# A change to a kernel

A Trainium2 kernel in Tile for eight cores. Each change is traced through the code before it is run; then its result is given, and at the end why.

## The inputs

From the reference program:

~~~python
D_MODEL = 1024
BATCH = 1
SEQ = 256
DEPTH = 2
DEC_BATCH = 1
DEC_SEQ = 256
PAST_LEN = 128
HA = 8
D_NOPE = 64
D_ROPE = 32
D_V = 64
D_CQ = 384
D_C = 256
ROPE_BASE = 10000.0
QB = 128
MLA_SCALE = (D_NOPE + D_ROPE) ** -0.5
HB = 8
KVB = 2
GQ = HB // KVB
HD = 64
WINDOW = 128
WB = 128
WIN_SCALE = HD ** -0.5
NUM_BUCKETS = 32
MAX_DIST = 128
N_GROUPS = 4
EPG = 8
N_EXPERTS = N_GROUPS * EPG
TOP_K = 2
D_EXPERT = 256
MOE_BLK = 256
SPLITS = [D_CQ, D_CQ + D_C, D_CQ + D_C + D_ROPE,
          D_CQ + D_C + D_ROPE + HB * HD,
          D_CQ + D_C + D_ROPE + HB * HD + KVB * HD,
          D_CQ + D_C + D_ROPE + HB * HD + 2 * KVB * HD,
          D_CQ + D_C + D_ROPE + HB * HD + 2 * KVB * HD + D_MODEL]
N_IN = SPLITS[-1] + D_MODEL
EPS = 1e-6
NEG = -1e30
kernel_name = 'hybrid_mla_wingqa_hiermoe_encoder'
_drawn_inputs = setup_float32
def setup_float32(seed: int = 0) -> dict:
    key = jax.random.key(0)
    ks = jax.random.split(key, 24)
    L, D, F, E = DEPTH, D_MODEL, D_EXPERT, N_EXPERTS
    def nrm(k, shape, scale):
        return jax.random.normal(k, shape, jnp.float32) * scale
    return {
        'x_prompt': nrm(ks[0], (BATCH, SEQ, D), 1.0),
        'x_sample': nrm(ks[1], (DEC_BATCH, DEC_SEQ, D), 1.0),
        'rel_bias': nrm(ks[2], (NUM_BUCKETS, HB), 0.5),
        'ln_mix': 1.0 + nrm(ks[3], (L, D), 0.02),
        'w_in': nrm(ks[4], (L, D, N_IN), D ** -0.5),
        'ln_cq': 1.0 + nrm(ks[5], (L, D_CQ), 0.02),
        'ln_ckv': 1.0 + nrm(ks[6], (L, D_C), 0.02),
        'w_uq': nrm(ks[7], (L, D_CQ, HA * (D_NOPE + D_ROPE)), D_CQ ** -0.5),
        'w_ukv': nrm(ks[8], (L, D_C, HA * (D_NOPE + D_V)), D_C ** -0.5),
        'w_oa': nrm(ks[9], (L, HA * D_V, D), (HA * D_V) ** -0.5),
        'sink': nrm(ks[10], (L, HB), 0.5),
        'w_ob': nrm(ks[11], (L, HB * HD, D), (HB * HD) ** -0.5),
        'w_out': nrm(ks[12], (L, D, D), D ** -0.5),
        'ln_ffn': 1.0 + nrm(ks[13], (L, D), 0.02),
        'w_gr': nrm(ks[14], (L, D, N_GROUPS), D ** -0.5),
        'b_gr': nrm(ks[15], (L, N_GROUPS), 0.01),
        'w_er': nrm(ks[16], (L, D, E), D ** -0.5),
        'b_er': nrm(ks[17], (L, E), 0.01),
        'w_gate': nrm(ks[18], (L, E, D, F), D ** -0.5),
        'w_up': nrm(ks[19], (L, E, D, F), D ** -0.5),
        'w_down': nrm(ks[20], (L, E, F, D), F ** -0.5),
        'ln_final': 1.0 + nrm(ks[21], (D,), 0.02),
    }
def setup_float32(seed=0):
    import zlib
    import numpy as np
    out = dict(_drawn_inputs(seed))
    spreads = {}
    factors = {'ln_mix': 3.139,
     'ln_cq': 4.628,
     'sink': 41.064,
     'b_gr': 11.657,
     'ln_final': 20.648,
     'b_er': 3.184}
    for name, (base, spread) in spreads.items():
        noise = np.random.default_rng([zlib.crc32(name.encode()), seed]).standard_normal(out[name].shape)
        drawn = base * np.exp(spread * noise) if base else spread * noise
        out[name] = __import__('jax').numpy.asarray(drawn.astype(out[name].dtype))
    for name, factor in factors.items():
        out[name] = (out[name] * factor).astype(out[name].dtype)
    return out
def setup_inputs():
    return {k: jnp.asarray(v).astype(jnp.bfloat16) for k, v in setup_float32(0).items()}
~~~

## The kernel

This version passes the check below. Parts that the changes do not touch are left out, as marked.

~~~python
import math
import numpy as np
import ml_dtypes
import concourse.bass as bass
import concourse.tile as tile
from concourse import mybir
from concourse.kernels.custom_comms.mesh import tile_mesh_allgather_device, tile_mesh_alltoall_device
BF = mybir.dt.bfloat16
HF = mybir.dt.float16
F32 = mybir.dt.float32
I32 = mybir.dt.int32
ALU = mybir.AluOpType
ACTF = mybir.ActivationFunctionType
AX = mybir.AxisListType
CORES = [list(range(8))]
ALLAX = ("core_a", "core_b", "hbm")
L = 2
EPS = 1e-6
MLA_SCALE = 96 ** -0.5
SLOT = 64
BIG = 4096.0
NEG = -1e30
C_CQ, C_CKV, C_KR, C_QB, C_KB, C_VB, C_GA, C_GB = 0, 384, 640, 672, 1184, 1312, 1440, 2464
def input_shard_spec():
    return {
        "x_prompt": (None, ("core_b", "hbm"), None),
        "x_sample": (None, ("core_b", "hbm"), None),
        "w_gate": (None, ALLAX, None, None),
        "w_up": (None, ALLAX, None, None),
        "w_down": (None, ALLAX, None, None),
    }
def bc(ap, axis, n):
    shp = list(ap.shape)
    shp[axis] = n
    return ap.broadcast_to(shp)
def _bucket(rel):
    n = np.abs(rel)
    nf = np.maximum(n, 1).astype(np.float32)
    v = np.log(nf / np.float32(8)) / np.float32(math.log(16.0)) * np.float32(8)
    large = np.minimum(8 + v.astype(np.int32), 15)
    return np.where(rel > 0, 16, 0) + np.where(n < 8, n, large)
def _tables():
    rel = np.arange(-255, 257)
    oh = np.zeros((33, 512), np.float32)
    oh[_bucket(rel), np.arange(512)] = 8.0
    oh[:32][:, np.abs(rel) > 128] = 0.0
    oh[32] = np.where(np.abs(rel) > 128, NEG, 0.0)
# ... lines 48 to 50 left out
    cs = np.zeros((4, 32, 2, 64), np.float32)
# ... lines 52 to 70 left out
def kernel(tc, ins, outs):
    nc = tc.nc
    PE, V, S, G, SY = nc.tensor, nc.vector, nc.scalar, nc.gpsimd, nc.sync
# ... lines 74 to 79 left out
    iota_d = nc.inline_tensor(np.ascontiguousarray(cst_np[:, 384:448]), name="c_iota")
    bias_d = nc.dram_tensor("bias_scratch", [8, 320], BF)
# ... lines 82 to 85 left out
    with ExitStack() as es:
        cpool = es.enter_context(tc.sbuf_pool(name="const", bufs=1))
# ... lines 88 to 91 left out
        def bank(shape, dt=F32, name="bank"):
            return pp.tile(shape, dt, name=name, tag="bank")
        xa = ap.tile([64, 2, 1024], BF, name="xa", tag="t4", bufs=6)
        SY.dma_start(out=xa[:, 0, :], in_=ins["x_prompt"][0])
        SY.dma_start(out=xa[:, 1, :], in_=ins["x_sample"][0])
        cst = cpool.tile([128, 384], HF, name="cst")
        S.dma_start(out=cst[:], in_=cst_d[:, :])
        sel = cpool.tile([64, 2, 64], BF, name="sel")
        S.dma_start(out=sel[:], in_=sel_d[bass.ds(ps4 * 64, 64), :].rearrange("p (a b) -> p a b", a=2))
        gv = cpool.tile([64, 128], BF, name="gv")
        V.memset(gv[:], 0.0)
        S.dma_start(out=gv[0:16, :], in_=ins["ln_mix"].rearrange("l (k p) -> (l k) p", p=128))
        S.dma_start(out=gv[16:32, :], in_=ins["ln_ffn"].rearrange("l (k p) -> (l k) p", p=128))
        S.dma_start(out=gv[32:40, :], in_=ins["ln_final"].rearrange("(k p) -> k p", p=128))
        S.dma_start(out=gv[40:46, :], in_=ins["ln_cq"].rearrange("l (k p) -> (l k) p", p=128))
        S.dma_start(out=gv[46:50, :], in_=ins["ln_ckv"].rearrange("l (k p) -> (l k) p", p=128))
        oht = cpool.tile([33, 320], BF, name="oht")
        S.dma_start(out=oht[:], in_=oh_d[:, bass.ds(192 - pb * 64, 320)])
        rb = cpool.tile([33, 8], BF, name="rb")
        V.memset(rb[32:33, :], 1.0)
        S.dma_start(out=rb[0:32, :], in_=ins["rel_bias"][:, :])
        cs = cpool.tile([96, 2, 64], F32, name="cs")
        S.dma_start(out=cs[64:96], in_=cs_d[bass.ds(pb * 32, 32), :].rearrange("p (a b) -> p a b", a=2))
        sink = cpool.tile([128, 2, 4], BF, name="sink")
# ... lines 116 to 120 left out
        cstb = cpool.tile([128, 128], BF, name="cstb")
        V.tensor_copy(cstb[:], cst[:, 0:128])
        identb = cstb[:]
        id32 = cpool.tile([128, 128], F32, name="id32")
        V.tensor_copy(id32[:], cst[:, 0:128])
        flipb = cpool.tile([128, 128], BF, name="flipb")
# ... lines 127 to 129 left out
        ones = cpool.tile([128, 128], BF, name="ones")
        V.memset(ones[:], 1.0)
        one32 = cpool.tile([128, 128], F32, name="one32")
        V.memset(one32[:], 1.0)
        sink8 = cpool.tile([128, 2, 4], F32, name="sink8")
        V.tensor_scalar(sink8[:], sink[:], 8.0, None, ALU.mult)
        gps = bank([128, 64], BF)
        PE.transpose(gps[:], gv[:], identb[0:64, 0:64])
        gain = cpool.tile([128, 50], F32, name="gain")
        V.tensor_scalar(gain[:, 0:40], gps[:, 0:40], 32.0, None, ALU.mult)
        V.tensor_scalar(gain[:, 40:46], gps[:, 40:46], 384 ** 0.5, None, ALU.mult)
        V.tensor_scalar(gain[:, 46:50], gps[:, 46:50], 16.0, None, ALU.mult)
        x = ap.tile([128, 8, 64], F32, name="x", tag="x", bufs=2)
# ... lines 143 to 147 left out
        bps = bank([8, 320])
        PE.matmul(bps[:], lhsT=rb[:], rhs=oht[:], start=True, stop=True)
        bsb = cpool.tile([8, 320], BF, name="bsb")
        V.tensor_copy(bsb[:], bps[:])
        S.dma_start(out=bias_d[:, :], in_=bsb[:])
        biasf = ap.tile([128, 4, 256], BF, name="biasf", tag="t2", bufs=5)
        for i in range(2):
            src = bias_d[4 * i:4 * i + 4, :]
            srcap = bass.AP(tensor=src.tensor, offset=4 * i * 320, ap=[[1, 64], [320, 4], [1, 256]])
            S.dma_start(out=biasf[64 * i:64 * i + 64], in_=srcap)
        bias = cpool.tile([128, 4, 256], BF, name="bias")
        for jp in range(2):
            fps = bank([128, 2, 256])
            PE.matmul(fps[:], lhsT=flipb[:], rhs=biasf[:, 2 * jp:2 * jp + 2, :], start=True, stop=True)
            V.tensor_copy(bias[:, 2 * jp:2 * jp + 2, :], fps[:])
        iota = cpool.tile([128, 64], F32, name="iota")
        S.dma_start(out=iota[:], in_=iota_d[:, :])
        brow = cpool.tile([1, 2, 36], BF, name="brow")
        for l in range(L):
            S.dma_start(out=brow[:, l, 0:4], in_=ins["b_gr"][l:l + 1, :])
            S.dma_start(out=brow[:, l, 4:36], in_=ins["b_er"][l:l + 1, :])
        wr = cpool.tile([128, 2, 8, 36], BF, name="wr")
        for l in range(L):
            S.dma_start(out=wr[:, l, :, 0:4], in_=ins["w_gr"][l].rearrange("(k p) e -> p k e", p=128))
            S.dma_start(out=wr[:, l, :, 4:36], in_=ins["w_er"][l].rearrange("(k p) e -> p k e", p=128))
        def fnorm(src, K, g0, nfeat, out):
            sq = ap.tile([128, K, 64], F32, name="sq", tag="sq")
            S.activation(sq[:], src, ACTF.Square)
            xg = ap.tile([128, K, 64], F32, name="xg", tag="t2", bufs=5)
            for k in range(K):
                V.tensor_scalar(xg[:, k, :], src[:, k, :], gain[:, g0 + k:g0 + k + 1], None, ALU.mult)
            ss = bank([64, 1])
            for k in range(K):
                PE.matmul(ss[:], lhsT=sq[:, k, :], rhs=one32[:, 0:1], start=(k == 0), stop=(k == K - 1))
            nt = ap.tile([64, 4], F32, name="nt", tag="nt", bufs=2)
            sv, y, t = nt[:, 0:1], nt[:, 1:2], nt[:, 2:3]
            V.tensor_scalar(sv, ss[:], nfeat * EPS, None, ALU.add)
            V.tensor_scalar(t.bitcast(I32), sv.bitcast(I32), 1, None, ALU.logical_shift_right)
            V.tensor_scalar(y.bitcast(I32), t.bitcast(I32), -1, 0x5F3759DF, ALU.mult, ALU.add)
            for _ in range(3):
                V.tensor_scalar(t, y, y, sv, ALU.mult, ALU.mult)
                V.tensor_scalar(t, t, -0.5, 1.5, ALU.mult, ALU.add)
                V.tensor_tensor(y, y, t, ALU.mult)
            dg = ap.tile([64, 64], F32, name="dg", tag="dg", bufs=2)
            V.tensor_scalar(dg[:], id32[0:64, 0:64], y, None, ALU.mult)
            rs_ = bank([128, 1, 64])
            PE.matmul(rs_[:, 0, :], lhsT=one32[0:64, :], rhs=dg[:], start=True, stop=True)
            V.tensor_tensor(out, xg[:], bc(rs_[:], 1, K), ALU.mult)
        def hilo(src, shape, tag, p=slice(0, 128), **kw):
            hi = ap.tile(shape, HF, name=tag + "_hi", tag=tag + "_hi", **kw)
            lo = ap.tile(shape, HF, name=tag + "_lo", tag=tag + "_lo", **kw)
            S.copy(hi[p], src)
            V.tensor_tensor(lo[p], src, hi[p], ALU.subtract)
            return hi, lo
        for l in range(L):
            win = ins["w_in"][l].rearrange("(k p) n -> p k n", p=128)
            wz = wpool.tile([128, 8, 1440], BF, name="wz")
            for a, b, n in ((C_CKV, C_QB, 2), (C_KB, C_GA, 2), (0, C_CKV, 2), (C_QB, C_KB, 4)):
                for i in range(n):
                    c = slice(8 // n * i, 8 // n * (i + 1))
                    SY.dma_start(out=wz[:, c, a:b], in_=win[:, c, a:b])
            wuq = wpool.tile([128, 3, 768], BF, name="wuq")
            for i in range(3):
                SY.dma_start(out=wuq[:, i], in_=ins["w_uq"][l][128 * i:128 * i + 128, :])
            wukv = wpool.tile([128, 2, 1024], BF, name="wukv")
            for i in range(2):
                SY.dma_start(out=wukv[:, i], in_=ins["w_ukv"][l][128 * i:128 * i + 128, :])
            wgs = []
            for gi in range(3):
                wgt = mpool.tile([128, 6144], BF, name="wm")
                wgs.append(wgt)
            wgv = [wgs[gi][:].rearrange("p (k n) -> p k n", n=2048) for gi in range(3)]
            for k in range(8):
                for i in range(2):
                    SY.dma_start(out=wgv[k // 3][:, k % 3, 1024 * i:1024 * i + 1024], in_=win[:, k, C_GA + 1024 * i:C_GA + 1024 * i + 1024])
            woa = wpool.tile([128, 4, 1024], BF, name="woa")
            for i in range(4):
                SY.dma_start(out=woa[:, i], in_=ins["w_oa"][l][128 * i:128 * i + 128, :])
            wob = wpool.tile([128, 4, 1024], BF, name="wob")
            for i in range(2):
                wobv = ins["w_ob"][l][256 * i:256 * i + 256, :].rearrange("(j p) n -> p j n", p=64)
                for j in range(2):
                    SY.dma_start(out=wob[64 * i:64 * i + 64, 2 * j:2 * j + 2], in_=wobv[:, 2 * j:2 * j + 2])
            wout = wpool.tile([128, 8, 1024], BF, name="wout")
            for i in range(8):
                SY.dma_start(out=wout[:, i], in_=ins["w_out"][l][128 * i:128 * i + 128, :])
            ew = []
            for e in range(4):
                wme = mpool.tile([128, 6144], BF, name="wm")
                wgu = wme[:, 0:4096].rearrange("p (k n) -> p k n", k=8)
                wdn = wme[:, 4096:6144].rearrange("p (k n) -> p k n", k=2)
                for i in range(2):
                    c = slice(4 * i, 4 * i + 4)
                    SY.dma_start(out=wgu[:, c, 0:256], in_=ins["w_gate"][l, e].rearrange("(k p) n -> p k n", p=128)[:, c])
                    SY.dma_start(out=wgu[:, c, 256:512], in_=ins["w_up"][l, e].rearrange("(k p) n -> p k n", p=128)[:, c])
                for i in range(2):
                    SY.dma_start(out=wdn[:, i], in_=ins["w_down"][l, e][128 * i:128 * i + 128, :])
                ew.append((wgu, wdn))
            wkr = wpool.tile([128, 8, 32], BF, name="wkr")
            G.tensor_copy(wkr[:, :, 0:16], wz[:, :, C_KR + 16:C_KR + 32])
            G.tensor_copy(wkr[:, :, 16:32], wz[:, :, C_KR:C_KR + 16])
            wqr = wpool.tile([128, 3, 8, 32], BF, name="wqr")
# ... lines 250 to 253 left out
            hf32 = ap.tile([128, 8, 64], F32, name="hf32", tag="t2", bufs=5)
            fnorm(x[:], 8, 8 * l, 1024, hf32[:])
            h = ap.tile([128, 8, 64], HF, name="h", tag="h", bufs=2)
            hl = ap.tile([128, 8, 64], HF, name="hl", tag="hl")
            S.copy(h[:], hf32[:])
            V.tensor_tensor(hl[:], hf32[:], h[:], ALU.subtract)
            def zmm(out, a, b):
                for k in range(8):
                    PE.matmul(out, lhsT=wz[:, k, a:b], rhs=h[:, k, :], start=(k == 0), stop=False)
                    PE.matmul(out, lhsT=wz[:, k, a:b], rhs=hl[:, k, :], start=False, stop=(k == 7))
            kvs = ap.tile([128, 9, 64], HF, name="kvs", tag="kvs")
# ... lines 265 to 276 left out
            ckf = ap.tile([128, 2, 64], F32, name="ckf", tag="ckf")
            fnorm(ckv[:], 2, 46 + 2 * l, 256, ckf[:])
            S.copy(kvs[:, 0:2, :], ckf[:])
            V.tensor_tensor(kvs[:, 7:9, :], ckf[:], kvs[:, 0:2, :], ALU.subtract)
            S.copy(kvs[:, 2:4, :], kvb[:])
            V.tensor_tensor(kvs[:, 5:7, :], kvb[:], kvs[:, 2:4, :], ALU.subtract)
            krt = ap.tile([96, 2, 64], F32, name="krt", tag="krt")
            V.tensor_tensor(krt[64:96], kr[64:96], cs[64:96], ALU.mult)
            V.tensor_tensor(krt[64:96, 0, :], krt[64:96, 0, :], krt[64:96, 1, :], ALU.add)
            V.tensor_copy(kvs[64:96, 4, :], krt[64:96, 0, :])
            V.tensor_tensor(kvs[96:128, 4, :], krt[64:96, 0, :], kvs[64:96, 4, :], ALU.subtract)
            kvall = ap.tile([128, 8, 576], HF, name="kvall", tag="s8", bufs=1)
# ... lines 289 to 292 left out
            cqf = ap.tile([128, 3, 64], F32, name="cqf", tag="cqf")
            fnorm(cq[:], 3, 40 + 3 * l, 384, cqf[:])
# ... lines 295 to 302 left out
            qbs = ap.tile([128, 4, 64], HF, name="qbs", tag="qbs")
            S.copy(qbs[:], qb[:])
            qbl = ap.tile([128, 4, 64], HF, name="qbl", tag="qbl")
            V.tensor_tensor(qbl[:], qb[:], qbs[:], ALU.subtract)
# ... lines 307 to 316 left out
            qt1 = ap.tile([96, 2, 8, 64], F32, name="qt1", tag="t4", bufs=6)
# ... lines 318 to 324 left out
            gt = ap.tile([128, 2, 8, 64], F32, name="gt", tag="t4", bufs=6)
            for m in range(2):
# ... lines 327 to 332 left out
                S.activation(gt[:, m], gp[:], ACTF.Tanh, scale=0.5)
            kvv = kvall[:].rearrange("p r (s t) -> p r s t", s=9)
            kv = ap.tile([128, 9, 4, 64], HF, name="kv", tag="kv")
            for sl in range(9):
                V.tensor_copy(kv[:, sl], kvv[:, bass.ds(ps4 * 4, 4), sl, :])
            kT = ap.tile([96, 8, 256], HF, name="kT", tag="t4", bufs=6)
            kTl = ap.tile([96, 8, 256], HF, name="kTl", tag="t4", bufs=6)
# ... lines 340 to 350 left out
            va = ap.tile([128, 2, 2, 512], HF, name="va", tag="va")
# ... lines 352 to 363 left out
            vb = ap.tile([128, 2, 2, 128], HF, name="vb", tag="vb")
            V.tensor_copy(vb[:], vbp[:])
            oT = []
            for br in (1, 0):
                P = ap.tile([128, 4, 256], F32, name="P", tag="t4", bufs=6)
                mx = ap.tile([128, 4], F32, name="mx", tag="mx", bufs=2)
                nm = ap.tile([128, 4], F32, name="nm", tag="nm", bufs=2)
                den = ap.tile([128, 4], F32, name="den", tag="den", bufs=2)
# ... lines 372 to 401 left out
                if br == 1:
                    ds_ = ap.tile([128, 4], F32, name="ds_", tag="ds_")
# ... lines 404 to 409 left out
                PT = ap.tile([128, 2, 2, 4, 128], HF, name="PT", tag="t4", bufs=6)
# ... lines 411 to 427 left out
            mt = ap.tile([128, 2, 8, 64], F32, name="mt", tag="t4", bufs=6)
# ... lines 429 to 442 left out
            x1 = ap.tile([128, 8, 64], F32, name="x1", tag="x", bufs=2)
            V.scalar_tensor_tensor(x1[:], xo[:], 0.5, x[:], ALU.mult, ALU.add)
            h2f = ap.tile([128, 8, 64], F32, name="h2f", tag="t2", bufs=5)
            fnorm(x1[:], 8, 16 + 8 * l, 1024, h2f[:])
            h2 = ap.tile([128, 8, 2, 64], HF, name="h2", tag="t2", bufs=5)
            h2l = ap.tile([128, 8, 2, 64], HF, name="h2l", tag="t2", bufs=5)
# ... lines 449 to 455 left out
            htok = ap.tile([128, 512], HF, name="htok", tag="htok")
            V.tensor_copy(htok[:], htp[:].rearrange("p k c -> p (k c)"))
            h2all = ap.tile([128, 8, 512], HF, name="h2all", tag="r8", bufs=1)
            tile_mesh_allgather_device(tc, h2all[:], htok[:], "R p f -> S p R f", replica_groups=CORES, stream="m")
            lg = bank([128, 36])
            PE.matmul(lg[:], lhsT=ones[0:1, :], rhs=brow[:, l, :], start=True, stop=False)
            for q, hx in enumerate((h2, h2l)):
                for k in range(8):
                    PE.matmul(lg[:], lhsT=hx[:, k].rearrange("p c t -> p (c t)"), rhs=wr[:, l, k, :], start=False, stop=(q == 1 and k == 7))
            lgs = ap.tile([128, 36], F32, name="lgs", tag="lgs")
            V.tensor_copy(lgs[:], lg[:])
            st = ap.tile([128, 16], F32, name="st", tag="st")
            m8 = ap.tile([128, 8], F32, name="m8", tag="m8")
            gm = ap.tile([128, 4], F32, name="gm", tag="gm")
            em = ap.tile([128, 32], F32, name="em", tag="em")
            pe_ = ap.tile([128, 32], F32, name="pe_", tag="pe_")
            ge = ap.tile([128, 4], F32, name="ge", tag="ge")
# ... lines 473 to 480 left out
            gt_ = ap.tile([128, 32], F32, name="gt_", tag="gt_")
# ... lines 482 to 484 left out
            gout = ap.tile([128, 8, 4], F32, name="gout", tag="gout")
            V.tensor_scalar(gout[:].rearrange("p r e -> p (r e)"), gt_[:], st[:, 6:7], None, ALU.mult)
            gin = ap.tile([128, 8, 4], F32, name="gin", tag="gin")
            tile_mesh_alltoall_device(tc, gin[:], gout[:], replica_groups=CORES, stream="g")
            mask = ap.tile([128, 8, 4], HF, name="mask", tag="mask")
            V.tensor_scalar(mask[:], gin[:], 0.0, None, ALU.is_gt)
            gb = ap.tile([128, 8, 4], HF, name="gb", tag="gb")
# ... lines 492 to 496 left out
            posm = ap.tile([128, 8, 4], F32, name="posm", tag="posm")
            V.scalar_tensor_tensor(posm[:], mask[:], -BIG, pos[:], ALU.mult, ALU.add)
            oh = ap.tile([128, 8, 4, 64], HF, name="oh", tag="t4", bufs=6)
# ... lines 500 to 505 left out
            xe = ap.tile([128, 8, 256], HF, name="xe", tag="t4", bufs=6)
# ... lines 507 to 520 left out
            gsb = ap.tile([128, 2], F32, name="gsb", tag="gsb")
# ... lines 522 to 527 left out
            ohT = ap.tile([128, 2, 512], HF, name="ohT", tag="t2", bufs=5)
            V.tensor_copy(ohT[:], otp[:].rearrange("p a r t -> p a (r t)"))
            y = ap.tile([128, 2, 1024], HF, name="y", tag="t4", bufs=6)
            for pr in range(2):
                hm = ap.tile([128, 2, 2, 64], HF, name="hm", tag="hm", bufs=2)
                for i in range(2):
# ... lines 534 to 539 left out
                    th = ap.tile([128, 2, 64], F32, name="th", tag="th", bufs=2)
# ... lines 541 to 552 left out
            ms = ap.tile([128, 8, 8, 64], HF, name="ms", tag="s8", bufs=1)
# ... lines 554 to 561 left out
            mr = ap.tile([128, 8, 512], HF, name="mr", tag="r8", bufs=1)
# ... lines 563 to 566 left out
            x2 = ap.tile([128, 8, 64], F32, name="x2", tag="x", bufs=2)
            V.tensor_tensor(x2[:].rearrange("p k t -> p (k t)"), rs[:], x1[:].rearrange("p k t -> p (k t)"), ALU.add)
            x = x2
        hf = ap.tile([128, 8, 64], BF, name="hf", tag="h", bufs=2)
        fnorm(x[:], 8, 32, 1024, hf[:])
        ftp = bank([128, 4, 128], BF)
        for k in range(8):
            PE.transpose(ftp[64 * (k // 4):64 * (k // 4) + 64, k % 4, :], hf[:, k, :], identb)
        ft = ap.tile([128, 512], BF, name="ft", tag="htok")
        V.tensor_copy(ft[:], ftp[:].rearrange("p k c -> p (k c)"))
        fall = ap.tile([128, 8, 512], BF, name="fall", tag="r8", bufs=1)
        tile_mesh_allgather_device(tc, fall[:], ft[:], "R p f -> S p R f", replica_groups=CORES, stream="m")
        for s in range(2):
            ov = outs[s][0].rearrange("(r t) f -> t r f", t=64)
            for hfv in range(2):
                (SY if hfv else S).dma_start(out=ov[:, :, 512 * hfv:512 * hfv + 512], in_=fall[64 * hfv:64 * hfv + 64, 4 * s:4 * s + 4, :])
~~~

## The check

Each version is built for the chip and then run in the instruction-level simulator with its race detector on. The run must end, and the outputs must be finite and agree with the reference within bounds. A version can fail by a data race, a semaphore race, a deadlock, NaN or inf, wrong values, a read of memory that it has not written, or a refusal by the build. The simulator fills memory that was never written with NaN and refuses most reads of bytes that still belong to an earlier tile. Tile gives a tile its slot at its first write; tiles of one tag take their slots in the order in which the code first writes them, while other ready work may be reordered; a deadlock over slots is found when the kernel is built.

## Change 1, to the kernel above

~~~diff
--- before.py
+++ after.py
@@ -89,9 +89,15 @@
         mpool = es.enter_context(tc.sbuf_pool(name="wm", bufs=4))
         ap = es.enter_context(tc.sbuf_pool(name="act", bufs=1))
         pp = es.enter_context(tc.psum_pool(name="ps", bufs=8))
+        inflight = []
+        def wload(out, in_):
+            d = SY.dma_start(out=out, in_=in_)
+            if len(inflight) >= 4:
+                tc.add_manual_dep(d.ins, inflight[-4].name, mybir.DependencyInfo(mybir.DependencyClass.Sync, mybir.DependencyReason.DATA), reason="load window")
+            inflight.append(d.ins)
         def bank(shape, dt=F32, name="bank"):
             return pp.tile(shape, dt, name=name, tag="bank")
-        xa = ap.tile([64, 2, 1024], BF, name="xa", tag="t4", bufs=6)
+        xa = ap.tile([64, 2, 1024], BF, name="xa", tag="t4", bufs=5)
         SY.dma_start(out=xa[:, 0, :], in_=ins["x_prompt"][0])
         SY.dma_start(out=xa[:, 1, :], in_=ins["x_sample"][0])
         cst = cpool.tile([128, 384], HF, name="cst")
@@ -101,10 +107,10 @@
         gv = cpool.tile([64, 128], BF, name="gv")
         V.memset(gv[:], 0.0)
         S.dma_start(out=gv[0:16, :], in_=ins["ln_mix"].rearrange("l (k p) -> (l k) p", p=128))
-        S.dma_start(out=gv[16:32, :], in_=ins["ln_ffn"].rearrange("l (k p) -> (l k) p", p=128))
-        S.dma_start(out=gv[32:40, :], in_=ins["ln_final"].rearrange("(k p) -> k p", p=128))
-        S.dma_start(out=gv[40:46, :], in_=ins["ln_cq"].rearrange("l (k p) -> (l k) p", p=128))
-        S.dma_start(out=gv[46:50, :], in_=ins["ln_ckv"].rearrange("l (k p) -> (l k) p", p=128))
+        S.dma_start(out=gv[16:22, :], in_=ins["ln_cq"].rearrange("l (k p) -> (l k) p", p=128))
+        S.dma_start(out=gv[22:26, :], in_=ins["ln_ckv"].rearrange("l (k p) -> (l k) p", p=128))
+        SY.dma_start(out=gv[32:48, :], in_=ins["ln_ffn"].rearrange("l (k p) -> (l k) p", p=128))
+        SY.dma_start(out=gv[48:56, :], in_=ins["ln_final"].rearrange("(k p) -> k p", p=128))
         oht = cpool.tile([33, 320], BF, name="oht")
         S.dma_start(out=oht[:], in_=oh_d[:, bass.ds(192 - pb * 64, 320)])
         rb = cpool.tile([33, 8], BF, name="rb")
@@ -135,64 +141,53 @@
         V.tensor_scalar(sink8[:], sink[:], 8.0, None, ALU.mult)
         gps = bank([128, 64], BF)
         PE.transpose(gps[:], gv[:], identb[0:64, 0:64])
-        gain = cpool.tile([128, 50], F32, name="gain")
-        V.tensor_scalar(gain[:, 0:40], gps[:, 0:40], 32.0, None, ALU.mult)
-        V.tensor_scalar(gain[:, 40:46], gps[:, 40:46], 384 ** 0.5, None, ALU.mult)
-        V.tensor_scalar(gain[:, 46:50], gps[:, 46:50], 16.0, None, ALU.mult)
+        gain = cpool.tile([128, 64], F32, name="gain")
+        V.tensor_copy(gain[:], gps[:])
         x = ap.tile([128, 8, 64], F32, name="x", tag="x", bufs=2)
         xps = bank([128, 8, 64])
         for k in range(8):
             for m in range(2):
                 PE.matmul(xps[:, k, :], lhsT=xa[:, m, k * 128:(k + 1) * 128], rhs=sel[:, m, :], start=(m == 0), stop=(m == 1))
         V.tensor_copy(x[:], xps[:])
-        bps = bank([8, 320])
-        PE.matmul(bps[:], lhsT=rb[:], rhs=oht[:], start=True, stop=True)
-        bsb = cpool.tile([8, 320], BF, name="bsb")
-        V.tensor_copy(bsb[:], bps[:])
-        S.dma_start(out=bias_d[:, :], in_=bsb[:])
-        biasf = ap.tile([128, 4, 256], BF, name="biasf", tag="t2", bufs=5)
-        for i in range(2):
-            src = bias_d[4 * i:4 * i + 4, :]
-            srcap = bass.AP(tensor=src.tensor, offset=4 * i * 320, ap=[[1, 64], [320, 4], [1, 256]])
-            S.dma_start(out=biasf[64 * i:64 * i + 64], in_=srcap)
-        bias = cpool.tile([128, 4, 256], BF, name="bias")
-        for jp in range(2):
-            fps = bank([128, 2, 256])
-            PE.matmul(fps[:], lhsT=flipb[:], rhs=biasf[:, 2 * jp:2 * jp + 2, :], start=True, stop=True)
-            V.tensor_copy(bias[:, 2 * jp:2 * jp + 2, :], fps[:])
-        iota = cpool.tile([128, 64], F32, name="iota")
-        S.dma_start(out=iota[:], in_=iota_d[:, :])
-        brow = cpool.tile([1, 2, 36], BF, name="brow")
-        for l in range(L):
-            S.dma_start(out=brow[:, l, 0:4], in_=ins["b_gr"][l:l + 1, :])
-            S.dma_start(out=brow[:, l, 4:36], in_=ins["b_er"][l:l + 1, :])
-        wr = cpool.tile([128, 2, 8, 36], BF, name="wr")
-        for l in range(L):
-            S.dma_start(out=wr[:, l, :, 0:4], in_=ins["w_gr"][l].rearrange("(k p) e -> p k e", p=128))
-            S.dma_start(out=wr[:, l, :, 4:36], in_=ins["w_er"][l].rearrange("(k p) e -> p k e", p=128))
-        def fnorm(src, K, g0, nfeat, out):
-            sq = ap.tile([128, K, 64], F32, name="sq", tag="sq")
-            S.activation(sq[:], src, ACTF.Square)
+        mhalf = cpool.tile([128, 1], F32, name="mhalf")
+        V.memset(mhalf[:], -0.5)
+        def gained(src, K, g0, dup=False):
             xg = ap.tile([128, K, 64], F32, name="xg", tag="t2", bufs=5)
+            V.tensor_tensor(xg[:], src, bc(gain[:, g0:g0 + K].rearrange("p (k o) -> p k o", o=1), 2, 64), ALU.mult)
+            return xg
+        def rstd_of(src, K, nfeat, M=64, newton=False):
+            dt_ = BF if K == 8 else F32
+            sq = ap.tile([128, K, M // 64, 64], dt_, name="sq", tag="sq")
+            S.activation(sq[:, :, 0, :], src, ACTF.Square)
+            if M == 128:
+                V.tensor_copy(sq[:, :, 1, :], sq[:, :, 0, :])
+            one = (ones if K == 8 else one32)[:, 0:1]
+            ss = bank([M, 1])
             for k in range(K):
-                V.tensor_scalar(xg[:, k, :], src[:, k, :], gain[:, g0 + k:g0 + k + 1], None, ALU.mult)
-            ss = bank([64, 1])
-            for k in range(K):
-                PE.matmul(ss[:], lhsT=sq[:, k, :], rhs=one32[:, 0:1], start=(k == 0), stop=(k == K - 1))
-            nt = ap.tile([64, 4], F32, name="nt", tag="nt", bufs=2)
+                PE.matmul(ss[:], lhsT=sq[:, k].rearrange("p c t -> p (c t)"), rhs=one, start=(k == 0), stop=(k == K - 1))
+            nt = ap.tile([M, 4], F32, name="nt", tag="nt", bufs=4)
             sv, y, t = nt[:, 0:1], nt[:, 1:2], nt[:, 2:3]
-            V.tensor_scalar(sv, ss[:], nfeat * EPS, None, ALU.add)
+            V.tensor_scalar(sv, ss[:], 1.0 / nfeat, EPS, ALU.mult, ALU.add)
+            if not newton:
+                G.tensor_tensor(y, sv, mhalf[0:M, :], ALU.pow)
+                return y
             V.tensor_scalar(t.bitcast(I32), sv.bitcast(I32), 1, None, ALU.logical_shift_right)
             V.tensor_scalar(y.bitcast(I32), t.bitcast(I32), -1, 0x5F3759DF, ALU.mult, ALU.add)
             for _ in range(3):
                 V.tensor_scalar(t, y, y, sv, ALU.mult, ALU.mult)
                 V.tensor_scalar(t, t, -0.5, 1.5, ALU.mult, ALU.add)
                 V.tensor_tensor(y, y, t, ALU.mult)
+            return y
+        def spread(y):
             dg = ap.tile([64, 64], F32, name="dg", tag="dg", bufs=2)
             V.tensor_scalar(dg[:], id32[0:64, 0:64], y, None, ALU.mult)
             rs_ = bank([128, 1, 64])
             PE.matmul(rs_[:, 0, :], lhsT=one32[0:64, :], rhs=dg[:], start=True, stop=True)
-            V.tensor_tensor(out, xg[:], bc(rs_[:], 1, K), ALU.mult)
+            return rs_
+        def fnorm(src, K, g0, nfeat, out, newton=False):
+            y = rstd_of(src, K, nfeat, newton=newton)
+            xg = gained(src, K, g0)
+            V.tensor_tensor(out, xg[:], bc(spread(y)[:], 1, K), ALU.mult)
         def hilo(src, shape, tag, p=slice(0, 128), **kw):
             hi = ap.tile(shape, HF, name=tag + "_hi", tag=tag + "_hi", **kw)
             lo = ap.tile(shape, HF, name=tag + "_lo", tag=tag + "_lo", **kw)
@@ -205,13 +200,43 @@
             for a, b, n in ((C_CKV, C_QB, 2), (C_KB, C_GA, 2), (0, C_CKV, 2), (C_QB, C_KB, 4)):
                 for i in range(n):
                     c = slice(8 // n * i, 8 // n * (i + 1))
-                    SY.dma_start(out=wz[:, c, a:b], in_=win[:, c, a:b])
+                    wload(out=wz[:, c, a:b], in_=win[:, c, a:b])
+            if l == 0:
+                bps = bank([8, 320])
+                PE.matmul(bps[:], lhsT=rb[:], rhs=oht[:], start=True, stop=True)
+                bsb = cpool.tile([8, 320], BF, name="bsb")
+                V.tensor_copy(bsb[:], bps[:])
+                SY.dma_start(out=bias_d[:, :], in_=bsb[:])
+                biasf = ap.tile([128, 4, 256], BF, name="biasf", tag="t2", bufs=5)
+                for i in range(2):
+                    src = bias_d[4 * i:4 * i + 4, :]
+                    srcap = bass.AP(tensor=src.tensor, offset=4 * i * 320, ap=[[1, 64], [320, 4], [1, 256]])
+                    SY.dma_start(out=biasf[64 * i:64 * i + 64], in_=srcap)
+                bias = cpool.tile([128, 4, 256], BF, name="bias")
+                for jp in range(2):
+                    fps = bank([128, 2, 256])
+                    PE.matmul(fps[:], lhsT=flipb[:], rhs=biasf[:, 2 * jp:2 * jp + 2, :], start=True, stop=True)
+                    V.tensor_copy(bias[:, 2 * jp:2 * jp + 2, :], fps[:])
+                iota = cpool.tile([128, 64], F32, name="iota")
+                SY.dma_start(out=iota[:], in_=iota_d[:, :])
+                brow = cpool.tile([1, 2, 36], BF, name="brow")
+                for lz in range(L):
+                    SY.dma_start(out=brow[:, lz, 0:4], in_=ins["b_gr"][lz:lz + 1, :])
+                    SY.dma_start(out=brow[:, lz, 4:36], in_=ins["b_er"][lz:lz + 1, :])
+                wr = cpool.tile([128, 2, 8, 36], BF, name="wr")
+                for lz in range(L):
+                    SY.dma_start(out=wr[:, lz, :, 0:4], in_=ins["w_gr"][lz].rearrange("(k p) e -> p k e", p=128))
+                    SY.dma_start(out=wr[:, lz, :, 4:36], in_=ins["w_er"][lz].rearrange("(k p) e -> p k e", p=128))
+                bps2 = bank([128, 2, 36])
+                PE.matmul(bps2[:], lhsT=ones[0:1, :], rhs=brow[:], start=True, stop=True)
+                browb = cpool.tile([128, 2, 36], F32, name="browb")
+                V.tensor_copy(browb[:], bps2[:])
             wuq = wpool.tile([128, 3, 768], BF, name="wuq")
             for i in range(3):
-                SY.dma_start(out=wuq[:, i], in_=ins["w_uq"][l][128 * i:128 * i + 128, :])
+                wload(out=wuq[:, i], in_=ins["w_uq"][l][128 * i:128 * i + 128, :])
             wukv = wpool.tile([128, 2, 1024], BF, name="wukv")
             for i in range(2):
-                SY.dma_start(out=wukv[:, i], in_=ins["w_ukv"][l][128 * i:128 * i + 128, :])
+                wload(out=wukv[:, i], in_=ins["w_ukv"][l][128 * i:128 * i + 128, :])
             wgs = []
             for gi in range(3):
                 wgt = mpool.tile([128, 6144], BF, name="wm")
@@ -219,18 +244,18 @@
             wgv = [wgs[gi][:].rearrange("p (k n) -> p k n", n=2048) for gi in range(3)]
             for k in range(8):
                 for i in range(2):
-                    SY.dma_start(out=wgv[k // 3][:, k % 3, 1024 * i:1024 * i + 1024], in_=win[:, k, C_GA + 1024 * i:C_GA + 1024 * i + 1024])
+                    wload(out=wgv[k // 3][:, k % 3, 1024 * i:1024 * i + 1024], in_=win[:, k, C_GA + 1024 * i:C_GA + 1024 * i + 1024])
             woa = wpool.tile([128, 4, 1024], BF, name="woa")
             for i in range(4):
-                SY.dma_start(out=woa[:, i], in_=ins["w_oa"][l][128 * i:128 * i + 128, :])
+                wload(out=woa[:, i], in_=ins["w_oa"][l][128 * i:128 * i + 128, :])
             wob = wpool.tile([128, 4, 1024], BF, name="wob")
             for i in range(2):
                 wobv = ins["w_ob"][l][256 * i:256 * i + 256, :].rearrange("(j p) n -> p j n", p=64)
                 for j in range(2):
-                    SY.dma_start(out=wob[64 * i:64 * i + 64, 2 * j:2 * j + 2], in_=wobv[:, 2 * j:2 * j + 2])
+                    wload(out=wob[64 * i:64 * i + 64, 2 * j:2 * j + 2], in_=wobv[:, 2 * j:2 * j + 2])
             wout = wpool.tile([128, 8, 1024], BF, name="wout")
             for i in range(8):
-                SY.dma_start(out=wout[:, i], in_=ins["w_out"][l][128 * i:128 * i + 128, :])
+                wload(out=wout[:, i], in_=ins["w_out"][l][128 * i:128 * i + 128, :])
             ew = []
             for e in range(4):
                 wme = mpool.tile([128, 6144], BF, name="wm")
@@ -238,10 +263,10 @@
                 wdn = wme[:, 4096:6144].rearrange("p (k n) -> p k n", k=2)
                 for i in range(2):
                     c = slice(4 * i, 4 * i + 4)
-                    SY.dma_start(out=wgu[:, c, 0:256], in_=ins["w_gate"][l, e].rearrange("(k p) n -> p k n", p=128)[:, c])
-                    SY.dma_start(out=wgu[:, c, 256:512], in_=ins["w_up"][l, e].rearrange("(k p) n -> p k n", p=128)[:, c])
+                    wload(out=wgu[:, c, 0:256], in_=ins["w_gate"][l, e].rearrange("(k p) n -> p k n", p=128)[:, c])
+                    wload(out=wgu[:, c, 256:512], in_=ins["w_up"][l, e].rearrange("(k p) n -> p k n", p=128)[:, c])
                 for i in range(2):
-                    SY.dma_start(out=wdn[:, i], in_=ins["w_down"][l, e][128 * i:128 * i + 128, :])
+                    wload(out=wdn[:, i], in_=ins["w_down"][l, e][128 * i:128 * i + 128, :])
                 ew.append((wgu, wdn))
             wkr = wpool.tile([128, 8, 32], BF, name="wkr")
             G.tensor_copy(wkr[:, :, 0:16], wz[:, :, C_KR + 16:C_KR + 32])
@@ -251,12 +276,16 @@
             for kt in range(3):
                 G.tensor_copy(wqr[:, kt, :, 0:16], wuqv[:, kt, :, 80:96])
                 G.tensor_copy(wqr[:, kt, :, 16:32], wuqv[:, kt, :, 64:80])
-            hf32 = ap.tile([128, 8, 64], F32, name="hf32", tag="t2", bufs=5)
-            fnorm(x[:], 8, 8 * l, 1024, hf32[:])
+            hg = gained(x[:], 8, 8 * l)
             h = ap.tile([128, 8, 64], HF, name="h", tag="h", bufs=2)
             hl = ap.tile([128, 8, 64], HF, name="hl", tag="hl")
-            S.copy(h[:], hf32[:])
-            V.tensor_tensor(hl[:], hf32[:], h[:], ALU.subtract)
+            S.copy(h[:], hg[:])
+            V.tensor_tensor(hl[:], hg[:], h[:], ALU.subtract)
+            rp = spread(rstd_of(x[:], 8, 1024))
+            rbc = ap.tile([128, 1, 64], F32, name="rbc", tag="rbc")
+            V.tensor_copy(rbc[:], rp[:])
+            csr = ap.tile([96, 2, 64], F32, name="csr", tag="csr")
+            V.tensor_tensor(csr[64:96], cs[64:96], bc(rbc[64:96], 1, 2), ALU.mult)
             def zmm(out, a, b):
                 for k in range(8):
                     PE.matmul(out, lhsT=wz[:, k, a:b], rhs=h[:, k, :], start=(k == 0), stop=False)
@@ -275,13 +304,17 @@
             zmm(kvb[:, 0, :], C_KB, C_KB + 128)
             zmm(kvb[:, 1, :], C_VB, C_VB + 128)
             ckf = ap.tile([128, 2, 64], F32, name="ckf", tag="ckf")
-            fnorm(ckv[:], 2, 46 + 2 * l, 256, ckf[:])
+            ckz = ap.tile([128, 2, 64], F32, name="ckz", tag="ckz")
+            V.tensor_tensor(ckz[:], ckv[:], bc(rbc[:], 1, 2), ALU.mult)
+            fnorm(ckz[:], 2, 22 + 2 * l, 256, ckf[:])
             S.copy(kvs[:, 0:2, :], ckf[:])
             V.tensor_tensor(kvs[:, 7:9, :], ckf[:], kvs[:, 0:2, :], ALU.subtract)
-            S.copy(kvs[:, 2:4, :], kvb[:])
-            V.tensor_tensor(kvs[:, 5:7, :], kvb[:], kvs[:, 2:4, :], ALU.subtract)
+            kbz = ap.tile([128, 2, 64], F32, name="kbz", tag="kbz")
+            V.tensor_tensor(kbz[:], kvb[:], bc(rbc[:], 1, 2), ALU.mult)
+            S.copy(kvs[:, 2:4, :], kbz[:])
+            V.tensor_tensor(kvs[:, 5:7, :], kbz[:], kvs[:, 2:4, :], ALU.subtract)
             krt = ap.tile([96, 2, 64], F32, name="krt", tag="krt")
-            V.tensor_tensor(krt[64:96], kr[64:96], cs[64:96], ALU.mult)
+            V.tensor_tensor(krt[64:96], kr[64:96], csr[64:96], ALU.mult)
             V.tensor_tensor(krt[64:96, 0, :], krt[64:96, 0, :], krt[64:96, 1, :], ALU.add)
             V.tensor_copy(kvs[64:96, 4, :], krt[64:96, 0, :])
             V.tensor_tensor(kvs[96:128, 4, :], krt[64:96, 0, :], kvs[64:96, 4, :], ALU.subtract)
@@ -291,7 +324,9 @@
             for j in range(3):
                 zmm(cq[:, j, :], 128 * j, 128 * j + 128)
             cqf = ap.tile([128, 3, 64], F32, name="cqf", tag="cqf")
-            fnorm(cq[:], 3, 40 + 3 * l, 384, cqf[:])
+            cqz = ap.tile([128, 3, 64], F32, name="cqz", tag="cqz")
+            V.tensor_tensor(cqz[:], cq[:], bc(rbc[:], 1, 3), ALU.mult)
+            fnorm(cqz[:], 3, 16 + 3 * l, 384, cqf[:], newton=True)
             cqn, cql = hilo(cqf[:], [128, 3, 64], "cqn")
             qb = bank([128, 4, 64])
             wzq = wz[:, :, C_QB:C_KB].rearrange("p k (i j c) -> p k j i c", i=2, j=4)
@@ -301,9 +336,11 @@
                         PE.matmul(qb[64 * i:64 * i + 64, j, :], lhsT=wzq[:, k, j, i, :], rhs=h[:, k, :], start=(k == 0), stop=False)
                         PE.matmul(qb[64 * i:64 * i + 64, j, :], lhsT=wzq[:, k, j, i, :], rhs=hl[:, k, :], start=False, stop=(k == 7))
             qbs = ap.tile([128, 4, 64], HF, name="qbs", tag="qbs")
-            S.copy(qbs[:], qb[:])
+            qbz = ap.tile([128, 4, 64], F32, name="qbz", tag="qbz")
+            V.tensor_tensor(qbz[:], qb[:], bc(rbc[:], 1, 4), ALU.mult)
+            S.copy(qbs[:], qbz[:])
             qbl = ap.tile([128, 4, 64], HF, name="qbl", tag="qbl")
-            V.tensor_tensor(qbl[:], qb[:], qbs[:], ALU.subtract)
+            V.tensor_tensor(qbl[:], qbz[:], qbs[:], ALU.subtract)
             qp = bank([96, 8, 64])
             qr = bank([96, 8, 64])
             for hh in range(8):
@@ -314,7 +351,7 @@
                     PE.matmul(qr[64:96, hh, :], lhsT=wqr[:, kt, hh, :], rhs=cqn[:, kt, :], start=(kt == 0), stop=False)
                     PE.matmul(qr[64:96, hh, :], lhsT=wqr[:, kt, hh, :], rhs=cql[:, kt, :], start=False, stop=(kt == 2))
             qT, qTl = hilo(qp[0:64], [96, 8, 64], "qT", slice(0, 64))
-            qt1 = ap.tile([96, 2, 8, 64], F32, name="qt1", tag="t4", bufs=6)
+            qt1 = ap.tile([96, 2, 8, 64], F32, name="qt1", tag="t4", bufs=5)
             cosb = bc(cs[64:96, 0:1, :], 1, 8)
             sinb = bc(cs[64:96, 1:2, :], 1, 8)
             V.tensor_tensor(qt1[64:96, 0], qp[64:96], cosb, ALU.mult)
@@ -322,7 +359,7 @@
             V.tensor_tensor(qt1[64:96, 0], qt1[64:96, 0], qt1[64:96, 1], ALU.add)
             S.copy(qT[64:96], qt1[64:96, 0])
             V.tensor_tensor(qTl[64:96], qt1[64:96, 0], qT[64:96], ALU.subtract)
-            gt = ap.tile([128, 2, 8, 64], F32, name="gt", tag="t4", bufs=6)
+            gt = ap.tile([128, 2, 8, 64], F32, name="gt", tag="t4", bufs=5)
             for m in range(2):
                 gp = bank([128, 8, 64])
                 for d in range(8):
@@ -330,13 +367,14 @@
                         w = wgv[k // 3][:, k % 3, 1024 * m + 128 * d:1024 * m + 128 * d + 128]
                         PE.matmul(gp[:, d, :], lhsT=w, rhs=h[:, k, :], start=(k == 0), stop=False)
                         PE.matmul(gp[:, d, :], lhsT=w, rhs=hl[:, k, :], start=False, stop=(k == 7))
-                S.activation(gt[:, m], gp[:], ACTF.Tanh, scale=0.5)
+                V.tensor_tensor(gt[:, m], gp[:], bc(rbc[:], 1, 8), ALU.mult)
+                S.activation(gt[:, m], gt[:, m], ACTF.Tanh, scale=0.5)
             kvv = kvall[:].rearrange("p r (s t) -> p r s t", s=9)
             kv = ap.tile([128, 9, 4, 64], HF, name="kv", tag="kv")
             for sl in range(9):
                 V.tensor_copy(kv[:, sl], kvv[:, bass.ds(ps4 * 4, 4), sl, :])
-            kT = ap.tile([96, 8, 256], HF, name="kT", tag="t4", bufs=6)
-            kTl = ap.tile([96, 8, 256], HF, name="kTl", tag="t4", bufs=6)
+            kT = ap.tile([96, 8, 256], HF, name="kT", tag="t4", bufs=5)
+            kTl = ap.tile([96, 8, 256], HF, name="kTl", tag="t4", bufs=5)
             for hp in range(4):
                 kp = bank([64, 2, 256])
                 for i in range(2):
@@ -365,7 +403,7 @@
             V.tensor_copy(vb[:], vbp[:])
             oT = []
             for br in (1, 0):
-                P = ap.tile([128, 4, 256], F32, name="P", tag="t4", bufs=6)
+                P = ap.tile([128, 4, 256], F32, name="P", tag="t4", bufs=5)
                 mx = ap.tile([128, 4], F32, name="mx", tag="mx", bufs=2)
                 nm = ap.tile([128, 4], F32, name="nm", tag="nm", bufs=2)
                 den = ap.tile([128, 4], F32, name="den", tag="den", bufs=2)
@@ -407,7 +445,7 @@
                 V.reciprocal(den[:], den[:])
                 for j in range(4):
                     V.tensor_scalar(P[:, j, :], P[:, j, :], den[:, j:j + 1], None, ALU.mult)
-                PT = ap.tile([128, 2, 2, 4, 128], HF, name="PT", tag="t4", bufs=6)
+                PT = ap.tile([128, 2, 2, 4, 128], HF, name="PT", tag="t4", bufs=5)
                 for kt in range(2):
                     ptp = bank([128, 4, 128])
                     for j in range(4):
@@ -425,7 +463,7 @@
                                 PE.matmul(op[c, j, :], lhsT=lhs, rhs=PT[:, u, kt, j, c], start=(kt == 0 and n == 0), stop=(kt == 1 and n == 2))
                 oT.append(hilo(op[:], [128, 4, 64], "o", bufs=2))
             ob, oa = oT
-            mt = ap.tile([128, 2, 8, 64], F32, name="mt", tag="t4", bufs=6)
+            mt = ap.tile([128, 2, 8, 64], F32, name="mt", tag="t4", bufs=5)
             for m, (w, o) in enumerate(((woa, oa), (wob, ob))):
                 yp = bank([128, 8, 64])
                 for d in range(8):
@@ -442,8 +480,8 @@
                         PE.matmul(xo[:, d, :], lhsT=wout[:, k, 128 * d:128 * d + 128], rhs=mg[q][:, k, :], start=(k == 0 and q == 0), stop=(k == 7 and q == 1))
             x1 = ap.tile([128, 8, 64], F32, name="x1", tag="x", bufs=2)
             V.scalar_tensor_tensor(x1[:], xo[:], 0.5, x[:], ALU.mult, ALU.add)
-            h2f = ap.tile([128, 8, 64], F32, name="h2f", tag="t2", bufs=5)
-            fnorm(x1[:], 8, 16 + 8 * l, 1024, h2f[:])
+            h2f = gained(x1[:], 8, 32 + 8 * l)
+            ry = rstd_of(x1[:], 8, 1024, M=128)
             h2 = ap.tile([128, 8, 2, 64], HF, name="h2", tag="t2", bufs=5)
             h2l = ap.tile([128, 8, 2, 64], HF, name="h2l", tag="t2", bufs=5)
             S.copy(h2[:, :, 0, :], h2f[:])
@@ -454,16 +492,15 @@
             for k in range(8):
                 PE.transpose(htp[64 * (k // 4):64 * (k // 4) + 64, k % 4, :], h2[:, k, 0, :], ident)
             htok = ap.tile([128, 512], HF, name="htok", tag="htok")
-            V.tensor_copy(htok[:], htp[:].rearrange("p k c -> p (k c)"))
+            V.tensor_scalar(htok[:], htp[:].rearrange("p k c -> p (k c)"), ry, None, ALU.mult)
             h2all = ap.tile([128, 8, 512], HF, name="h2all", tag="r8", bufs=1)
             tile_mesh_allgather_device(tc, h2all[:], htok[:], "R p f -> S p R f", replica_groups=CORES, stream="m")
             lg = bank([128, 36])
-            PE.matmul(lg[:], lhsT=ones[0:1, :], rhs=brow[:, l, :], start=True, stop=False)
             for q, hx in enumerate((h2, h2l)):
                 for k in range(8):
-                    PE.matmul(lg[:], lhsT=hx[:, k].rearrange("p c t -> p (c t)"), rhs=wr[:, l, k, :], start=False, stop=(q == 1 and k == 7))
+                    PE.matmul(lg[:], lhsT=hx[:, k].rearrange("p c t -> p (c t)"), rhs=wr[:, l, k, :], start=(q == 0 and k == 0), stop=(q == 1 and k == 7))
             lgs = ap.tile([128, 36], F32, name="lgs", tag="lgs")
-            V.tensor_copy(lgs[:], lg[:])
+            V.scalar_tensor_tensor(lgs[:], lg[:], ry, browb[:, l, :], ALU.mult, ALU.add)
             st = ap.tile([128, 16], F32, name="st", tag="st")
             m8 = ap.tile([128, 8], F32, name="m8", tag="m8")
             gm = ap.tile([128, 4], F32, name="gm", tag="gm")
@@ -496,14 +533,14 @@
                 PE.matmul(pos[:, sft:8, :], lhsT=ones[0:64, :], rhs=mask[0:64, 0:8 - sft, :], start=False, stop=(sft == 7))
             posm = ap.tile([128, 8, 4], F32, name="posm", tag="posm")
             V.scalar_tensor_tensor(posm[:], mask[:], -BIG, pos[:], ALU.mult, ALU.add)
-            oh = ap.tile([128, 8, 4, 64], HF, name="oh", tag="t4", bufs=6)
+            oh = ap.tile([128, 8, 4, 64], HF, name="oh", tag="t4", bufs=5)
             V.tensor_tensor(
                 oh[:].rearrange("p r e s -> p (r e) s"),
                 bc(posm[:].rearrange("p r (e o) -> p (r e) o", o=1), 2, 64),
                 bc(iota[:].rearrange("p (o s) -> p o s", o=1), 1, 32),
                 ALU.is_equal,
             )
-            xe = ap.tile([128, 8, 256], HF, name="xe", tag="t4", bufs=6)
+            xe = ap.tile([128, 8, 256], HF, name="xe", tag="t4", bufs=5)
             for kk in range(2):
                 xg = [bank([128, 2, 256]) for _ in range(2)]
                 for k2 in range(2):
@@ -527,7 +564,7 @@
                     PE.transpose(otp[:, pr, r, :], oh[0:64, r, 2 * pr:2 * pr + 2, :].rearrange("p e s -> p (e s)"), ident[0:64, 0:64])
             ohT = ap.tile([128, 2, 512], HF, name="ohT", tag="t2", bufs=5)
             V.tensor_copy(ohT[:], otp[:].rearrange("p a r t -> p a (r t)"))
-            y = ap.tile([128, 2, 1024], HF, name="y", tag="t4", bufs=6)
+            y = ap.tile([128, 2, 1024], HF, name="y", tag="t4", bufs=5)
             for pr in range(2):
                 hm = ap.tile([128, 2, 2, 64], HF, name="hm", tag="hm", bufs=2)
                 for i in range(2):
@@ -568,7 +605,7 @@
             V.tensor_tensor(x2[:].rearrange("p k t -> p (k t)"), rs[:], x1[:].rearrange("p k t -> p (k t)"), ALU.add)
             x = x2
         hf = ap.tile([128, 8, 64], BF, name="hf", tag="h", bufs=2)
-        fnorm(x[:], 8, 32, 1024, hf[:])
+        fnorm(x[:], 8, 48, 1024, hf[:])
         ftp = bank([128, 4, 128], BF)
         for k in range(8):
             PE.transpose(ftp[64 * (k // 4):64 * (k // 4) + 64, k % 4, :], hf[:, k, :], identb)
~~~

### Trace

1. The diff, in order.
- `wload`: each load from the fifth gets a Sync dependency naming `inflight[-4]`.
- Tag `t4`: 6 slots become 5.
- `gv` rows move, two loads go to `SY`; `gain` is 64 columns, unscaled.
- The bias, `iota`, `brow` and `wr` set-up moves into `l == 0` on `SY`; `browb` is new.
- `fnorm` splits into `gained`, `rstd_of` (bf16 squares for K=8, power on `G`) and `spread`; `nt` gets 4 slots.
- `h` holds `x*gain` without the norm; `rbc`, `csr`, `ckz`, `kbz`, `cqz`, `qbz` apply it later.
- Gates: `V` multiplies into `gt`, then Tanh runs in place.
- FFN: `ry` scales `htok` and the logits; the router bias is added after the matmuls.

2. Gain rows. `ln_mix` 0:16, `ln_cq` 16:22, `ln_ckv` 22:26, `ln_ffn` 32:48, `ln_final` 48:56. Reads at l=0 and l=1: mix 0:8 and 8:16; cq 16:19 and 19:22; ckv 22:24 and 24:26; ffn 32:40 and 40:48; final 48:56. All agree. Rows 26:32 and 56:64 hold `V.memset(gv[:], 0.0)`, so the 64-column `V.tensor_copy(gain[:], gps[:])` reads only written values.

3. Scale. Before, the gain was times sqrt(n) and the root was of `ss + n*EPS`. Now the gain is plain and `sv = ss/n + EPS`. Since sqrt(n)/sqrt(ss + n*EPS) = 1/sqrt(ss/n + EPS), the two are equal for 1024, 256 and 384.

4. Can the delayed norm miss a consumer? The projections from `h` are `ckv`, `kvb`, `kr`, `cq`, `qb` and the gates. They are multiplied through `ckz`, `kbz`, `csr`, `cqz`, `qbz` and the `gt` multiply. The factor is per token, the tokens lie on the free axis, and `rbc` is [128,1,64] from an all-ones matmul against diag(y), so it holds the token factor on every partition. `kr` times `csr` covers both cosine and sine terms before their add. No printed consumer is missed.

5. The FFN side. `h2` is unscaled. `htp` has partition 64*(k//4)+t, so a [128,1] scale must repeat 64 tokens twice. `rstd_of(..., M=128)` writes `sq[:, :, 1, :]` from `sq[:, :, 0, :]`, and lhsT `sq[:, k]` flattened is 128 columns, so `ss` is [128,1] in exactly that layout. The logits use lhsT (c t), the same layout, and `lgs = lg*ry + browb[:, l, :]`, so the bias stays unscaled. The first logits matmul now carries `start=(q == 0 and k == 0)`, replacing the removed bias matmul's start. `browb` is ones times `brow` in fp32, written at l=0 and held in the const pool.

6. Is the bf16 square too coarse? Rounding is at most 2^-9 relative per term; over 1024 independent terms the mean moves by under about 1e-4 and the root by half that. The sums stay fp32 in PSUM. A common factor on a token's logits leaves their order alone except against the bias, so a flip in routing needs a near tie. `h` and `hl` still carry the fp16 pair, and x times a gain near 3 is far below fp16's limit. The low-rank norms keep fp32 squares. This is a small residual risk, not a fault.

7. Operand legality. `G.tensor_tensor(y, sv, mhalf[0:M, :], ALU.pow)` has SBUF operands only, so the Trainium skill's rule that GpSimd cannot touch PSUM holds; `sv` is first evacuated by `V`. The skill does not say whether pow is offered there; `sv` is positive, so the power is finite. The new `V` products have at most one PSUM input each, among them `ckv`, `kvb`, `cq`, `qb`, `gp`, `htp` and `lg`. `csr[64:96]` has its two SBUF inputs in the same quadrant.

8. Can five `t4` slots deadlock? First-write order: `xa`, then `qt1`, `gt`, `kT`, `kTl`, P1, PT1, P0, PT0, `mt`, `oh`, `xe`, `y`. `xa` is dead after the transposes into `x`. `qt1` is dead once `qT` is made, which needs no later `t4` tile. At PT1 the live ones are `gt`, `kT`, `kTl`, P1, and PT1 takes the fifth. P1 dies after PT1's transposes, giving P0 its slot. PT0 takes PT1's slot after the first branch's value matmuls, or `kT`'s after the scores. `mt` comes with only `gt` needing to stay from before. Slots come from a free pool, so `gt`'s long life does not block a fixed rotation. No cycle.

9. Other rings. `t2` loses `hf32` and a separate `h2f`; `biasf` is written before `hg`. `nt` has four uses per layer and four slots, and `ry` keeps its slot until its last reader, `lgs`. `rbc` has one slot; layer 1's write waits for layer 0's readers, none of which depends on it. `rp` and `ss` banks are released by `rbc` and `sv` copies.

10. The load window. Load 0 to 3 have no edge; load 4 names load 0; the last names the one four before it. If the second argument is the instruction waited for, every edge points backwards and agrees with `SY` order. The edge is attached to the new instruction's object with the older one's name, which fits that reading. The second to fourth expert tiles wait for slots held by the gate weights, whose users need only earlier loads. The moved `bias_d` store and `biasf` loads precede the later weights and need `rb`, `oht` from the `S` queue, so no ring forms. `bias_d` store and read are DMAs; the skill says queue order does not order them, but Tile tracks the dependency on that tensor and emits the wait.

11. Space. Freed: one 4096-byte `t4` slot. Added: `rbc` 256, `csr` 512, `ckz` 512, `kbz` 512, `cqz` 768, `qbz` 1024, making 3584; `browb` 288 and `gain` 56 make 3928; `mhalf` 4 and two `nt` slots of 16 make 3964. If each is rounded to 32 bytes, 4000. `sq` stays 2048 either way (8*64*4 or 8*2*64*2). The total does not grow.

12. Weighing. No fault stands. The riskiest new access is the shrunken `t4` ring, closed by P1 dying at `PT`'s transposes and by `kT` dying at the scores; next come the pow on `G` and the bf16 squares. The forecast is a pass.

Verdict before the run: it passes the check (chance of passing: 81 in 100).

### Result

The version passed the check.

## Why change 1 passed

A near version read memory that it had not written, or went out of bounds:

~~~text
concourse.bass_interp.WorkerFailure: Worker process crashed during simulation: 1 (exit code 1), 2 (exit code 1), 3 (exit code 1), 5 (exit code 1), 6 (exit code 1), 7 (exit code 1), 8 (exit code 1)
Worker 1 raised RuntimeError: Attempt to read data for sbuf tensor brow_205 (id: 28) accessed memory that's partially uninitialized
(The other workers' errors are in this exception's `raised`, and on stderr.)
~~~

From that version to this one (the hunks that bear on the fault; 3 others are left out):

~~~diff
--- before.py
+++ after.py
@@ -222,11 +221,11 @@
                 SY.dma_start(out=iota[:], in_=iota_d[:, :])
                 brow = cpool.tile([1, 2, 36], BF, name="brow")
-                for l in range(1):
-                    SY.dma_start(out=brow[:, l, 0:4], in_=ins["b_gr"][l:l + 1, :])
-                    SY.dma_start(out=brow[:, l, 4:36], in_=ins["b_er"][l:l + 1, :])
+                for lz in range(L):
+                    SY.dma_start(out=brow[:, lz, 0:4], in_=ins["b_gr"][lz:lz + 1, :])
+                    SY.dma_start(out=brow[:, lz, 4:36], in_=ins["b_er"][lz:lz + 1, :])
                 wr = cpool.tile([128, 2, 8, 36], BF, name="wr")
-                for l in range(1):
-                    SY.dma_start(out=wr[:, l, :, 0:4], in_=ins["w_gr"][l].rearrange("(k p) e -> p k e", p=128))
-                    SY.dma_start(out=wr[:, l, :, 4:36], in_=ins["w_er"][l].rearrange("(k p) e -> p k e", p=128))
+                for lz in range(L):
+                    SY.dma_start(out=wr[:, lz, :, 0:4], in_=ins["w_gr"][lz].rearrange("(k p) e -> p k e", p=128))
+                    SY.dma_start(out=wr[:, lz, :, 4:36], in_=ins["w_er"][lz].rearrange("(k p) e -> p k e", p=128))
                 bps2 = bank([128, 2, 36])
                 PE.matmul(bps2[:], lhsT=ones[0:1, :], rhs=brow[:], start=True, stop=True)
~~~

A place where this change can break is the new bias path. `PE.matmul(bps2[:], lhsT=ones[0:1, :], rhs=brow[:], start=True, stop=True)` reads the whole [1, 2, 36] tile during the `l == 0` pass, so both layers' rows must be loaded before it. Before the change each layer's matmul read only `brow[:, l, :]`.

Here `for lz in range(L):` with `L = 2` writes `brow[:, lz, 0:4]` and `brow[:, lz, 4:36]` for lz 0 and 1. That is 4 + 32 = 36 columns in each of two rows, all 72 values.

The near version had `for l in range(1):` around the same loads. Only row 0, 36 of the 72 values, was written, while the matmul still read `rhs=brow[:]`. Its message says a read of `brow_205` touched memory that is "partially uninitialized", which fits. The rule, that a plain matmul's read of never-written bytes is refused, comes from the message and the stated check.

The separate name `lz` also matters: a loop reusing `l` over `range(L)` would leave `l` at 1 for the rest of the first layer's body, including `gained(x[:], 8, 8 * l)` (not run).

On a chip. No chip run of this version is shown, and a pass in the simulator leaves that open.

The trace in hindsight. The forecast was right. Step 5 came nearest to the deciding place: "`browb` is ones times `brow` in fp32, written at l=0". It never asked whether both rows of `brow` are loaded by then, and step 12 ranked the `t4` ring as riskiest instead.

Step 6 has a false figure: "Rounding is at most 2^-9 relative per term". A bf16 value has 8 significant bits, so rounding to nearest can be off by up to 2^-8. Its conclusion, that the bf16 squares are no fault, held in the run.

The sums of step 11 are right: the six new tiles make 3584, `browb` and `gain` bring 3928, and `mhalf` with two `nt` slots 3964, under the 4096 bytes freed.

The run settles step 7's doubt about power on `G` in the simulator, and steps 8 and 10's slot and window orders. Step 10 rested on a reading of `add_manual_dep`.

To carry over. When a per-layer row read is replaced by one hoisted read of the whole tile, check that the loads before it cover every layer's row, and that the hoisted loop does not reuse the outer loop's variable.
